# A change to a kernel

A Trainium2 kernel in Tile. Each change is traced through the code before it is run; then its result is given, and at the end why.

## The inputs

From the reference program:

~~~python
D_MODEL = 1024
BATCH = 1
SEQ = 1024
DEPTH = 1
PLE_DIM = 256
CONV_DIM = D_MODEL
CONV_K = 3
RET_HEADS = 8
RET_DK = D_MODEL // 16
RET_DV = 2 * RET_DK
QK_W = RET_HEADS * RET_DK
V_W = RET_HEADS * RET_DV
RET_CHUNK = 128
ROPE_BASE = 10000.0
N_GROUPS = 4
EXPERTS_PER_GROUP = 8
N_EXPERTS = N_GROUPS * EXPERTS_PER_GROUP
TOP_K_IN_GROUP = 2
D_EXPERT = D_MODEL // 2
MOE_BLOCK = 128
EPS = 1e-6
W_IN_WIDTHS = (CONV_DIM, CONV_DIM, CONV_DIM, QK_W, QK_W, V_W, V_W, D_MODEL, D_MODEL)
W_IN_TOTAL = sum(W_IN_WIDTHS)
kernel_name = 'hybrid_conv_retention_hmoe'
_drawn_inputs = setup_inputs
def setup_inputs(seed: int = 0) -> dict:
    key = jax.random.key(seed)
    ks = jax.random.split(key, 24)
    f32 = jnp.float32
    def nrm(k, shape, scale):
        return jax.random.normal(k, shape, f32) * scale
    def gain(k, shape):
        return 1.0 + 0.02 * jax.random.normal(k, shape, f32)
    L = DEPTH
    return {
        'x': nrm(ks[0], (BATCH, SEQ, D_MODEL), 1.0),
        'p': nrm(ks[1], (DEPTH, BATCH, SEQ, PLE_DIM), 1.0),
        'g_mix': gain(ks[2], (L, D_MODEL)),
        'w_in': nrm(ks[3], (L, D_MODEL, W_IN_TOTAL), D_MODEL ** -0.5),
        'conv_w': nrm(ks[4], (L, CONV_K, CONV_DIM), CONV_K ** -0.5),
        'g_ret': gain(ks[5], (L, V_W)),
        'w_out_conv': nrm(ks[6], (L, CONV_DIM, D_MODEL), CONV_DIM ** -0.5),
        'w_out_ret': nrm(ks[7], (L, V_W, D_MODEL), V_W ** -0.5),
        'w_o': nrm(ks[8], (L, D_MODEL, D_MODEL), D_MODEL ** -0.5),
        'g_moe': gain(ks[9], (L, D_MODEL)),
        'w_rg': nrm(ks[10], (L, D_MODEL, N_GROUPS), D_MODEL ** -0.5),
        'b_rg': nrm(ks[11], (L, N_GROUPS), 0.01),
        'w_re': nrm(ks[12], (L, D_MODEL, N_EXPERTS), D_MODEL ** -0.5),
        'b_re': nrm(ks[13], (L, N_EXPERTS), 0.01),
        'w_exp_gate': nrm(ks[14], (L, N_EXPERTS, D_MODEL, D_EXPERT), D_MODEL ** -0.5),
        'w_exp_up': nrm(ks[15], (L, N_EXPERTS, D_MODEL, D_EXPERT), D_MODEL ** -0.5),
        'w_exp_down': nrm(ks[16], (L, N_EXPERTS, D_EXPERT, D_MODEL), D_EXPERT ** -0.5),
        'g_ple_in': gain(ks[17], (L, D_MODEL)),
        'w_ple_gate': nrm(ks[18], (L, D_MODEL, D_MODEL), D_MODEL ** -0.5),
        'w_ple_proj': nrm(ks[19], (L, PLE_DIM, D_MODEL), PLE_DIM ** -0.5),
        'g_ple_post': gain(ks[20], (L, D_MODEL)),
        'g_final': gain(ks[21], (D_MODEL,)),
    }
def setup_inputs(seed=0):
    import zlib
    import numpy as np
    out = dict(_drawn_inputs(seed))
    spreads = {}
    factors = {'g_ret': 4.861,
     'b_rg': 19.622,
     'b_re': 12.433,
     'g_ple_in': 22.902,
     'g_ple_post': 23.034,
     'g_final': 7.538,
     'g_moe': 3.354}
    for name, (base, spread) in spreads.items():
        noise = np.random.default_rng([zlib.crc32(name.encode()), seed]).standard_normal(out[name].shape)
        drawn = base * np.exp(spread * noise) if base else spread * noise
        out[name] = __import__('jax').numpy.asarray(drawn.astype(out[name].dtype))
    for name, factor in factors.items():
        out[name] = (out[name] * factor).astype(out[name].dtype)
    return out
~~~

## The kernel

This version passes the check below. Parts that the changes do not touch are left out, as marked.

~~~python
from contextlib import ExitStack
import numpy as np
import concourse.bass as bass
import concourse.tile as tile
from concourse import mybir
from concourse.bass import ds
from concourse._compat import with_exitstack
F32 = mybir.dt.float32
F32R = mybir.dt.float32r
BF = mybir.dt.bfloat16
I32 = mybir.dt.int32
AF = mybir.ActivationFunctionType
OP = mybir.AluOpType
AX = mybir.AxisListType
PSUM = bass.MemoryType.PSUM
DRAM = bass.MemoryType.DRAM
S, D, NH, DK, DV = 1024, 1024, 8, 64, 128
NG, EG, NE, DE, PD = 4, 8, 32, 512, 256
HT = 512
EPS = 1e-6
OOB = 5000.0
CAP = 96
NX = 24
C_ID, C_TRI, C_ONE, C_IOTA = 0, 128, 256, 384
C_TOK, C_REV4, C_REV8, C_MH, C_IOX, C_KC, C_ALL = 512, 528, 532, 540, 541, 565, 576
C_CAUS, C_QD, C_KD, C_G, C_MIX = 576, 704, 1216, 1224, 1228
C_CS, C_N = 1228, 2252
# ... lines 28 to 41 left out
    lg = np.log1p(-np.exp2(-5.0 - np.arange(NH, dtype=np.float64)))
# ... lines 43 to 56 left out
def tile_kernel(ctx, tc, cst, x, p, g_mix, w_in, conv_w, g_ret, w_out_conv, w_out_ret, w_o, g_moe,
# ... lines 58 to 60 left out
    V, A, P, T, Y = nc.vector, nc.scalar, nc.gpsimd, nc.tensor, nc.sync
# ... lines 62 to 64 left out
    w_ple_gate, w_ple_proj = w_ple_gate[0], w_ple_proj[0]
    w_exp_gate, w_exp_up, w_exp_down = w_exp_gate[0], w_exp_up[0], w_exp_down[0]
    def row_bcast(src, n):
        return bass.AP(tensor=src.tensor, offset=src.offset, ap=[[0, 128], [1, n]])
    cons = ctx.enter_context(tc.tile_pool(name="cons", bufs=1, side="left"))
    big = ctx.enter_context(tc.tile_pool(name="big", bufs=8, side="left"))
    dram = ctx.enter_context(tc.tile_pool(name="dram", bufs=1, space=DRAM))
    wst = ExitStack()
    wp = wst.enter_context(tc.tile_pool(name="wp", bufs=3, side="left", reuse_waits="tile"))
    dst = ExitStack()
    wk = dst.enter_context(tc.tile_pool(name="wk", bufs=2, side="right", reuse_waits="tile"))
    ps = dst.enter_context(tc.tile_pool(name="ps", bufs=1, space=PSUM, reuse_waits="tile"))
    def bt(name, dt=F32R):
        return big.tile([128, 4096], dt, name=name, tag="big", bufs=8)
    def w2k(name, dt=F32):
        return wk.tile([128, 512], dt, name=name, tag="w2k", bufs=7)
    def w4k(name, dt=F32):
        return wk.tile([128, 1024], dt, name=name, tag="w4k", bufs=2)
    def acc(name):
        return ps.tile([128, 512], F32, name=name, tag="acc", bufs=3)
    def trp(name):
        return ps.tile([128, 4, 128], F32, name=name, tag="tr", bufs=1)
    cs = cons.tile([128, C_ALL], F32, name="cs")
    Y.dma_start(out=cs, in_=cst[:, 0:C_ALL])
    cm = wk.tile([128, C_MIX - C_ALL], F32, name="cm", bufs=1)
    Y.dma_start(out=cm, in_=cst[:, C_ALL:C_MIX])
    ident = cs[:, C_ID:C_ID + 128]
# ... lines 92 to 101 left out
    mh = cs[:, C_MH:C_MH + 1]
    iox = cs[:, C_IOX:C_IOX + NX]
    kcap = cs[:, C_KC:C_KC + 10]
    vr = wk.tile([48, 128], F32, name="vr", bufs=1)
    Y.dma_start(out=vr[0:8], in_=g_mix.rearrange("o (a b) -> (o a) b", b=128))
    Y.dma_start(out=vr[8:16], in_=g_ret.rearrange("o (a b) -> (o a) b", b=128))
    Y.dma_start(out=vr[16:40], in_=conv_w[0].rearrange("k (a b) -> (k a) b", b=128))
    Y.dma_start(out=vr[40:48], in_=g_ple_in.rearrange("o (a b) -> (o a) b", b=128))
    vt = cons.tile([128, 48], F32, name="vt")
# ... lines 111 to 114 left out
    wr = cons.tile([128, 8, 36], F32, name="wr")
    Y.dma_start(out=wr[:, :, 0:4], in_=w_rg[0].rearrange("(p k) n -> p k n", k=8))
    Y.dma_start(out=wr[:, :, 4:36], in_=w_re[0].rearrange("(p k) n -> p k n", k=8))
    br = cons.tile([128, 36], F32, name="br")
    Y.dma_start(out=br[:, 0:4], in_=row_bcast(b_rg, 4))
    Y.dma_start(out=br[:, 4:36], in_=row_bcast(b_re, 32))
    state = wk.tile([128, 4, 256], F32, name="state", bufs=1)
    V.memset(state, 0.0)
    carry = wk.tile([128, 8, 2], F32, name="carry", bufs=1)
    V.memset(carry, 0.0)
    rwt = cons.tile([128, 8, 2], F32, name="rwt")
    asg = cons.tile([128, 2, 8, 32], F32, name="asg")
    asum = wk.tile([128, 8, 32], F32, name="asum", bufs=1)
    rank = cons.tile([128, 2, 8], F32, name="rank")
    lst = cons.tile([CAP, 32], F32, name="lst")
    x2d = dram.tile([S, D], F32, name="x2d")
    h2d = dram.tile([S, D], F32, name="h2d")
    yd = dram.tile([2 * S, D], F32, name="yd")
    pled = dram.tile([S, D], F32, name="pled")
    def split(src, hi, lo):
        A.activation(hi, src, AF.Copy)
        V.tensor_tensor(lo, src, hi, op=OP.subtract)
    def mm3(o, lh, ll, rh, rl, start, stop, skip=False):
        T.matmul(o, lh, rh, start=start, stop=False, skip_group_check=skip)
        T.matmul(o, lh, rl, start=False, stop=False, skip_group_check=skip)
        T.matmul(o, ll, rh, start=False, stop=stop, skip_group_check=skip)
    def wchunk(src, k0, nk, c0, nn, name):
        raw = wp.tile([128, 1024], F32, name=name + "r", tag="raw", bufs=2)
        hl = wp.tile([128, 2, 1024], F32R, name=name + "s", tag="hl", bufs=3)
        Y.dma_start(out=raw.rearrange("p (k n) -> p k n", k=nk),
                    in_=src[k0 * 128:(k0 + nk) * 128, c0:c0 + nn].rearrange("(k p) n -> p k n", p=128))
        split(raw, hl[:, 0], hl[:, 1])
        return hl.rearrange("p s (k n) -> p s k n", k=nk)
    def rstd(ss, n, name):
        m = wk.tile([128, 8], F32, name=name, tag="sm", bufs=4)
        w = ss.shape[-1]
        V.tensor_scalar(m[:, :w], ss, 1.0 / n, EPS, op0=OP.mult, op1=OP.add)
        P.tensor_tensor(m[:, :w], m[:, :w], mh.to_broadcast([128, w]), op=OP.pow)
        return m[:, :w]
    def sumsq(src, name, pool=wk):
        s = pool.tile([128, 8], F32, name=name, tag="sm", bufs=4)
        j = pool.tile([128, 1024], BF, name=name + "j", tag="w2k", bufs=7)
        A.activation(j, src, AF.Square, accum_out=s[:, 0:1])
        return s[:, 0:1]
    def norm_T(hf):
        hh, hl_ = bt("hh"), bt("hl")
        hv = hh.rearrange("p (k t) -> p k t", k=8)
        lv = hl_.rearrange("p (k t) -> p k t", k=8)
        for t in range(4):
            xt = w4k("xt")
            Y.dma_start(out=xt, in_=x[(hf * 4 + t) * 128:(hf * 4 + t + 1) * 128])
            rs = rstd(sumsq(xt, "xss"), D, "xrs")
            V.tensor_scalar(xt, xt, rs, None, op0=OP.mult)
            for g in range(2):
                pt = trp("xtp")
                for j in range(4):
                    k = g * 4 + j
                    T.transpose(pt[:, j], xt[:, k * 128:(k + 1) * 128], ident)
                ht = w2k("ht")
                h4 = ht.rearrange("p (a b) -> p a b", a=4)
                V.tensor_tensor(h4, pt, gmix[:, g * 4:g * 4 + 4, None].to_broadcast([128, 4, 128]), op=OP.mult)
                sl = (slice(None), slice(g * 4, g * 4 + 4), slice(t * 128, (t + 1) * 128))
                split(h4, hv[sl], lv[sl])
        return hv, lv
    def fm(o, wc, f, hv, lv):
        for k in range(8):
            mm3(o, wc[:, 0, k, f * 128:(f + 1) * 128], wc[:, 1, k, f * 128:(f + 1) * 128], hv[:, k], lv[:, k],
                k == 0, k == 7)
    def qkv(hf, hv, lv):
        qk = bt("qk", F32).rearrange("p (s t n) -> p s t n", s=2, t=4)
        vv = bt("vv", F32).rearrange("p (t n) -> p t n", t=4)
        rt = wk.tile([128, 4, 2, 64], F32, name="rt", bufs=1)
        Y.dma_start(out=rt.rearrange("p t s d -> p (t s d)"),
                    in_=cst[:, C_CS + hf * 512:C_CS + hf * 512 + 512])
        cosT, sinT = rt[:, :, 0], rt[:, :, 1]
        for cc in range(8):
# ... lines 191 to 227 left out
    def retention(hf, c, qk, vv, oT):
# ... lines 229 to 241 left out
        sm = []
        for par in range(2):
            sp = ps.tile([128, 4, 128], F32, name="sp", tag="S", bufs=2)
# ... lines 245 to 248 left out
            V.tensor_tensor(sb, sp, caus[:, None, :].to_broadcast([128, 4, 128]), op=OP.mult)
            sm.append(sb)
        for b in range(2):
            op = ps.tile([128, 4, 128], F32, name="op", tag="o", bufs=1)
# ... lines 253 to 263 left out
            o_sb = w2k("osb").rearrange("p (a b) -> p a b", a=4)
            A.activation(o_sb, op, AF.Copy)
            sq = w2k("osq").rearrange("p (a b) -> p a b", a=4)
            A.activation(sq, op, AF.Square)
            ss = wk.tile([128, 8], F32, name="oss", tag="sm", bufs=4)
            V.tensor_reduce(ss[:, 0:4], sq, axis=AX.X, op=OP.add)
            rs = rstd(ss[:, 0:4], DV, "ors")
            V.tensor_tensor(o_sb, o_sb, rs[:, :, None].to_broadcast([128, 4, 128]), op=OP.mult)
            pt = trp("otp")
            for j in range(4):
                T.transpose(pt[:, j], o_sb[:, j], ident)
            A.activation(oT[:, 4 * b:4 * b + 4, c * 128:(c + 1) * 128], pt, AF.Copy)
        if last:
            return
        kv = ps.tile([128, 4, 128], F32, name="kv", tag="kv", bufs=1)
# ... lines 279 to 283 left out
        for par in range(2):
            r = slice(par * 64, par * 64 + 64)
            sv = state[r, :, par * 128:par * 128 + 128]
            V.tensor_tensor(sv, sv, kv[r], op=OP.add)
            V.tensor_tensor(sv, sv, Gd[r, :, None].to_broadcast([64, 4, 128]), op=OP.mult)
    def conv_ft(f, wu, wc_, wb, j, hv, lv, zh, zl):
        u = acc("u")
        fm(u, wu, j, hv, lv)
        us = w2k("us")
        A.activation(us, u, AF.Copy)
        c = acc("c")
        fm(c, wc_, j, hv, lv)
        cu = wk.tile([128, 514], F32, name="cu", tag="cu", bufs=2)
        P.tensor_copy(cu[:, 0:2], carry[:, f])
        V.tensor_tensor(cu[:, 2:514], c, us, op=OP.mult)
        P.tensor_copy(carry[:, f], cu[:, 512:514])
        cv = w2k("cv")
        V.tensor_scalar(cv, cu[:, 0:512], cw[:, f:f + 1], None, op0=OP.mult)
        V.scalar_tensor_tensor(cv, cu[:, 1:513], cw[:, 8 + f:9 + f], cv, op0=OP.mult, op1=OP.add)
        V.scalar_tensor_tensor(cv, cu[:, 2:514], cw[:, 16 + f:17 + f], cv, op0=OP.mult, op1=OP.add)
        b = acc("b")
        fm(b, wb, j, hv, lv)
        V.tensor_tensor(cv, b, cv, op=OP.mult)
        split(cv, zh[:, f], zl[:, f])
    def sg_ft(f, ws, hv, lv, oT, rh, rl):
        s = acc("s")
        fm(s, ws, 0, hv, lv)
        sig = w2k("sig")
        A.activation(sig, s, AF.Sigmoid)
        V.scalar_tensor_tensor(sig, s, gret[:, f:f + 1], sig, op0=OP.mult, op1=OP.mult)
        V.tensor_tensor(sig, sig, oT[:, f], op=OP.mult)
        split(sig, rh[:, f], rl[:, f])
    def mix_ft(f, hv, lv, zh, zl, rh, rl, mhv, mlv):
        tt = []
        for mcol, ysrc, ah, al in ((7168, w_out_ret, rh, rl), (6144, w_out_conv, zh, zl)):
# ... lines 319 to 326 left out
        V.tensor_tensor(tt[0], tt[0], tt[1], op=OP.add)
        split(tt[0], mhv[:, f], mlv[:, f])
    def out_proj(hf, mhv, mlv):
        x2 = bt("x2", F32).rearrange("p (t n) -> p t n", t=4)
        Y.dma_start(out=x2, in_=x[hf * 512:(hf + 1) * 512].rearrange("(t p) n -> p t n", p=128))
        for cc in range(4):
            a = [acc("oa"), acc("ob")]
            for kh in range(2):
                wc = wchunk(w_o, kh * 4, 4, cc * 256, 256, "wo")
                for t in range(4):
                    for k in range(4):
                        kk = kh * 4 + k
                        mm3(a[t // 2][:, (t % 2) * 256:(t % 2) * 256 + 256],
                            mhv[:, kk, t * 128:(t + 1) * 128], mlv[:, kk, t * 128:(t + 1) * 128],
                            wc[:, 0, k], wc[:, 1, k], kk == 0 and t % 2 == 0, kk == 7, True)
            for b in range(2):
                sl = x2[:, b * 2:b * 2 + 2, cc * 256:(cc + 1) * 256]
                V.tensor_tensor(sl, a[b].rearrange("p (t n) -> p t n", t=2), sl, op=OP.add)
        return x2
    def router(hf, x2, gm):
        lg = wk.tile([128, 4, 36], F32, name="lg", bufs=1)
        for t in range(4):
            gt = hf * 4 + t
            Y.dma_start(out=x2d[gt * 128:(gt + 1) * 128], in_=x2[:, t])
            rs = rstd(sumsq(x2[:, t], "x2s"), D, "x2r")
            h2 = w4k("h2")
            V.scalar_tensor_tensor(h2, x2[:, t], rs, gm, op0=OP.mult, op1=OP.mult)
            Y.dma_start(out=h2d[gt * 128:(gt + 1) * 128], in_=h2)
            h2v = h2.rearrange("p (a k) -> p k a", k=8)
            hTs = []
            for g in range(2):
                pt = trp("h2p")
                for j in range(4):
                    T.transpose(pt[:, j], h2v[:, g * 4 + j], ident)
                hT = w2k("h2T").rearrange("p (a b) -> p a b", a=4)
                A.activation(hT, pt, AF.Copy)
                hTs.append(hT)
            lp = ps.tile([128, 512], F32, name="lp", tag="kv", bufs=1)
            for k in range(8):
                T.matmul(lp[:, 0:36], hTs[k // 4][:, k % 4], wr[:, k], start=k == 0, stop=k == 7)
            V.tensor_tensor(lg[:, t], lp[:, 0:36], br, op=OP.add)
        def sm(shape, name):
            return wk.tile([128] + shape, F32, name=name, bufs=1)
# ... lines 370 to 372 left out
        V.tensor_reduce(gx, gl, axis=AX.X, op=OP.max)
        dg, g1, t1 = sm([4, 4], "dg"), sm([4, 4], "g1"), sm([4], "t1")
        V.tensor_tensor(dg, gl, gx[:, :, None].to_broadcast([128, 4, 4]), op=OP.subtract)
        V.tensor_scalar(g1, dg, 0.0, None, op0=OP.is_ge)
        V.tensor_tensor(g1, g1, rev4[:, None, :].to_broadcast([128, 4, 4]), op=OP.mult)
        V.tensor_reduce(t1, g1, axis=AX.X, op=OP.max)
        V.tensor_tensor(g1, g1, t1[:, :, None].to_broadcast([128, 4, 4]), op=OP.is_equal)
        el = sm([4, 4, 8], "el")
        V.tensor_tensor(el, lg[:, :, 4:36].rearrange("p t (g e) -> p t g e", g=4),
                        g1[:, :, :, None].to_broadcast([128, 4, 4, 8]), op=OP.mult)
        ei = sm([4, 8], "ei")
# ... lines 384 to 398 left out
        rp = ps.tile([128, 16, 32], F32, name="rp", tag="kv", bufs=1)
        for t in range(4):
            gt = hf * 4 + t
            for u in range(gt + 1):
                T.matmul(rp[:, t], ones if u < gt else tri, asum[:, u], start=u == 0, stop=u == gt)
        rsel = sm([2, 4, 32], "rsel")
        for s in range(2):
            V.tensor_tensor(rsel[:, s], asg[:, s, h4], rp[:, 0:4], op=OP.mult)
        V.tensor_reduce(rank[:, :, h4], rsel, axis=AX.X, op=OP.add)
        lp2 = ps.tile([128, 512], F32, name="lp2", tag="kv", bufs=1)
# ... lines 409 to 424 left out
        V.tensor_reduce(gw, dg, axis=AX.X, op=OP.add)
# ... lines 426 to 428 left out
        V.tensor_scalar(dn, e2, 1.0, None, op0=OP.add)
        V.tensor_tensor(dn, dn, gw, op=OP.mult)
        V.reciprocal(rwt[:, h4, 0], dn)
        V.tensor_tensor(rwt[:, h4, 1], rwt[:, h4, 0], e2, op=OP.mult)
    ple = {}
    def ple_load():
        raw, rows = bt("pr", F32), bt("prow", F32)
        Y.dma_start(out=raw[:, 0:2048].rearrange("p (t n) -> p t n", t=8),
                    in_=p.rearrange("(t p) n -> p t n", p=128))
        Y.dma_start(out=raw[:, 2048:4096].rearrange("p (k n) -> p k n", k=2),
                    in_=w_ple_proj.rearrange("(k p) n -> p k n", p=128))
        Y.dma_start(out=rows[:, 0:1024], in_=row_bcast(g_ple_post, 1024))
        ple.update(raw=raw, rows=rows)
    def ple_rest():
        raw, rows = ple["raw"], ple["rows"]
        hi, lo = bt("ph"), bt("pl")
        split(raw[:, 2048:4096], hi[:, 2048:4096], lo[:, 2048:4096])
        pv = raw[:, 0:2048].rearrange("p (t n) -> p t n", t=8)
        for k in range(2):
            for g in range(2):
                pt = trp("pTp")
                for j in range(4):
                    T.transpose(pt[:, j], pv[:, g * 4 + j, k * 128:(k + 1) * 128], ident)
                c0 = k * 1024 + g * 512
                split(pt.rearrange("p a b -> p (a b)"), hi[:, c0:c0 + 512], lo[:, c0:c0 + 512])
        for t in range(8):
            a = [acc("pa"), acc("pb")]
            s = wk.tile([128, 8], F32, name="pss", tag="sm", bufs=4)
            for b in range(2):
                for k in range(2):
                    l0, r0 = k * 1024 + t * 128, 2048 + k * 1024 + b * 512
                    mm3(a[b], hi[:, l0:l0 + 128], lo[:, l0:l0 + 128], hi[:, r0:r0 + 512], lo[:, r0:r0 + 512],
                        k == 0, k == 1)
                j = w2k("pj", BF)
                A.activation(j[:, 0:512], a[b], AF.Square, accum_out=s[:, b:b + 1])
            V.tensor_tensor(s[:, 2:3], s[:, 0:1], s[:, 1:2], op=OP.add)
            rs = rstd(s[:, 2:3], D, "prs")
            po = w4k("po")
            for b in range(2):
                V.scalar_tensor_tensor(po[:, b * 512:(b + 1) * 512], a[b], rs, rows[:, b * 512:(b + 1) * 512],
                                       op0=OP.mult, op1=OP.mult)
            Y.dma_start(out=pled[t * 128:(t + 1) * 128], in_=po)
    wsrc = {0: (w_exp_gate, 8), 1: (w_exp_up, 8), 2: (w_exp_down, 4)}
    def wview(e, w):
        src, k = wsrc[w]
        return src[e].rearrange("(p k) n -> p (k n)", k=k)
    def prefetch0():
        r = []
        for w in range(2):
            raw = bt("raw0", F32)
            Y.dma_start(out=raw, in_=wview(0, w))
            r.append(raw)
        return r
    hT = norm_T(0)
    late = None
    for hf in range(2):
        hv, lv = hT
        qk, vv = qkv(hf, hv, lv)
        if late is not None:
            router(0, *late)
        oT = bt("oT", F32).rearrange("p (f t) -> p f t", f=8)
        zh, zl = (bt(n).rearrange("p (f t) -> p f t", f=8) for n in ("zh", "zl"))
        for c in range(4):
            retention(hf, c, qk, vv, oT)
            for f in (2 * c, 2 * c + 1):
                wu = wchunk(w_in, 0, 8, f * 128, 128, "wu")
# ... lines 495 to 500 left out
        mhv, mlv = (bt(n).rearrange("p (f t) -> p f t", f=8) for n in ("mh", "ml"))
# ... lines 502 to 505 left out
        gm = w4k("gm")
        Y.dma_start(out=gm, in_=row_bcast(g_moe, 1024))
        x2 = out_proj(hf, mhv, mlv)
        late = (x2, gm)
    ple_load()
    pre = prefetch0()
    router(1, *late)
    ple_rest()
    if 'x2' in dbg:
        for t in range(8):
            xx = w4k("xx")
            Y.dma_start(out=xx, in_=x2d[t * 128:(t + 1) * 128])
            Y.dma_start(out=dbg['x2'][t * 128:(t + 1) * 128], in_=xx)
        Y.dma_start(out=dbg['lst'], in_=lst)
        Y.dma_start(out=dbg['rwt'], in_=rwt)
        Y.dma_start(out=dbg['rank'], in_=rank)
    fl = cons.tile([128, 16], F32, name="fl")
    bid = cons.tile([128, 16], F32, name="bid")
    pos = cons.tile([128, 16], F32, name="pos")
    ebt = cons.tile([128, NX], F32, name="ebt")
    nxi = cons.tile([128, 1], I32, name="nxi")
    def extra_blocks():
        def sm(shape, name):
            t = w2k(name)[0:shape[0], 0:int(np.prod(shape[1:]))]
            return t.rearrange("p (a b) -> p a b", a=shape[1]) if len(shape) == 3 else t
# ... lines 531 to 535 left out
        V.tensor_reduce(fl, cmp_, axis=AX.X, op=OP.add)
        V.scalar_tensor_tensor(pos, fl, -float(CAP), rk, op0=OP.mult, op1=OP.add)
        cp = ps.tile([128, 512], F32, name="xp0", tag="kv", bufs=1)
# ... lines 539 to 545 left out
        V.tensor_reduce(ex, c7, axis=AX.X, op=OP.add)
        sp = ps.tile([128, 512], F32, name="xp1", tag="kv", bufs=1)
# ... lines 548 to 556 left out
        V.tensor_reduce(bid, sel, axis=AX.X, op=OP.add)
        V.tensor_tensor(bid, bid, fl, op=OP.add)
        has = sm([128, 16], "xhas")
        V.tensor_scalar(has, fl, 0.5, None, op0=OP.is_gt)
        V.tensor_tensor(bid, bid, has, op=OP.mult)
        V.tensor_scalar(bid, bid, -1.0, None, op0=OP.add)
        ep = ps.tile([128, 512], F32, name="xp2", tag="kv", bufs=1)
# ... lines 564 to 569 left out
        bp = ps.tile([128, 512], F32, name="xp3", tag="kv", bufs=1)
# ... lines 571 to 578 left out
    mr = mst.enter_context(tc.tile_pool(name="mr", bufs=4, side="left", reuse_waits="tile"))
    mw = mst.enter_context(tc.tile_pool(name="mw", bufs=1, side="right", reuse_waits="tile"))
    mp = mst.enter_context(tc.tile_pool(name="mp", bufs=1, space=PSUM, reuse_waits="tile"))
    fi = mw.tile([CAP, 2, 32], F32, name="fi")
    ii = cons.tile([CAP, 2, 32], I32, name="ii")
    def rows_to_index(src, ga, sc):
        V.tensor_scalar(sc, src, 0.5, OOB + 1.0, op0=OP.is_lt, op1=OP.mult)
        V.scalar_tensor_tensor(sc, src, -1.0, sc, op0=OP.add, op1=OP.add)
        V.tensor_scalar(ga, sc, float(S), -float(S), op0=OP.is_ge, op1=OP.mult)
        V.tensor_tensor(ga, ga, sc, op=OP.add)
# ... lines 589 to 591 left out
    for i in range(2):
        g = mw.tile([CAP, 1024], F32, name=f"xg{i}")
        P.memset(g, 0.0)
        xgs.append(g)
    def gather(e):
        g = xgs[e % 2]
        P.indirect_dma_start(out=g, out_offset=None, in_=h2d,
                             in_offset=bass.IndirectOffsetOnAxis(ap=ii[:, 0, e:e + 1], axis=0),
                             bounds_check=S - 1, oob_is_err=False)
        return g
    def wexp(e, w):
        hi, lo = bt("eh"), bt("el")
        v = wview(e, w)
        for h in range(2):
            sl = slice(h * 2048, h * 2048 + 2048)
            if e == 0 and w < 2:
                split(pre[w][:, sl], hi[:, sl], lo[:, sl])
            else:
                raw = mr.tile([128, 2048], F32, name="mraw", tag="mraw", bufs=4)
# ... lines 611 to 614 left out
    def expert_x(e):
        gv = gather(e).rearrange("t (a k) -> t k a", k=8)
        xh = mw.tile([128, 8, CAP], F32R, name="xh", tag="xh", bufs=2)
        xl = mw.tile([128, 8, CAP], F32R, name="xl", tag="xl", bufs=2)
        for g in range(2):
            pt = mp.tile([128, 4, CAP], F32, name="xp", tag="xp", bufs=2)
            for j in range(4):
                T.transpose(pt[:, j], gv[:, g * 4 + j], ident[0:CAP, 0:CAP])
            split(pt, xh[:, g * 4:g * 4 + 4], xl[:, g * 4:g * 4 + 4])
        return xh, xl
    def expert_in(e, xt):
        xh, xl = xt
        pp = []
        for w in range(2):
            wh, wl = wexp(e, w)
            o = mp.tile([CAP, 512], F32, name="gu"[w], tag="gu"[w], bufs=1)
# ... lines 631 to 633 left out
        sg = mw.tile([CAP, 512], F32, name="sg")
        A.activation(sg, pp[0], AF.Silu)
        hd = mw.tile([CAP, 512], F32, name="hd")
        V.tensor_tensor(hd, pp[1], sg, op=OP.mult)
        return hd
    def expert_hT(hd):
        hv = hd.rearrange("t (a k) -> t k a", k=4)
        pt = mp.tile([128, 4, CAP], F32, name="hp", tag="hp", bufs=1)
        for j in range(4):
            T.transpose(pt[:, j], hv[:, j], ident[0:CAP, 0:CAP])
        th = mw.tile([128, 4, CAP], F32R, name="th")
        tl = mw.tile([128, 4, CAP], F32R, name="tl")
        split(pt, th, tl)
        return th, tl
    def expert_out(e, ht):
        th, tl = ht
        wh, wl = wexp(e, 2)
        yt = mw.tile([CAP, 1024], F32, name="yt", bufs=2)
        for b in range(2):
            o = mp.tile([CAP, 512], F32, name="y", tag="y", bufs=2)
            for k in range(4):
                mm3(o, th[:, k], tl[:, k], wh[:, k, b * 512:(b + 1) * 512], wl[:, k, b * 512:(b + 1) * 512],
                    k == 0, k == 3)
            A.activation(yt[:, b * 512:(b + 1) * 512], o, AF.Copy)
        P.indirect_dma_start(out=yd, out_offset=bass.IndirectOffsetOnAxis(ap=ii[:, 1, e:e + 1], axis=0),
                             in_=yt, in_offset=None, bounds_check=2 * S - 1, oob_is_err=False)
# ... lines 660 to 662 left out
        hd = expert_in(e, xt)
# ... lines 664 to 669 left out
    wg = []
    for c in range(2):
        hi, lo = bt("fh"), bt("fl")
        for h in range(2):
            raw = mr.tile([128, 2048], F32, name="mraw", tag="mraw", bufs=4)
# ... lines 675 to 680 left out
    ctr = cons.tile([128, 1], F32, name="ctr")
    V.memset(ctr, 0.0)
    n_extra = nc.values_load(nxi[0:1, 0:1], min_val=0, max_val=NX - 1)
    with tc.For_i(0, n_extra, 1):
        with tc.tile_pool(name="lw", bufs=1, side="right") as lw, \
                tc.tile_pool(name="lp", bufs=1, space=PSUM) as lp:
            eq = lw.tile([128, NX], F32, name="leq")
            ef = lw.tile([128, 1], F32, name="lef")
            ei = lw.tile([128, 1], I32, name="lei")
# ... lines 690 to 695 left out
            for w in range(3):
                src, k = wsrc[w]
                raw = bt("lraw", F32)
                Y.dma_start(out=raw, in_=src[ds(ev, 1)].rearrange("o (p k) n -> p (o k n)", k=k))
                ws.append(raw.rearrange("p (k n) -> p k n", k=k))
            lp1 = lp.tile([128, 512], F32, name="lps", bufs=1)
            lid = lw.tile([128, 16], F32, name="lid")
# ... lines 703 to 705 left out
            for i in range(16):
                oh1 = lw.tile([128, CAP], F32, name="loh", bufs=2)
                V.tensor_scalar(oh1, iota[:, 0:CAP], pos[:, i:i + 1], None, op0=OP.is_equal)
                T.matmul(lp1[0:CAP, 0:1], oh1, lid[:, i:i + 1], start=i == 0, stop=i == 15)
            ll = lw.tile([CAP, 1], F32, name="ll")
            lf = lw.tile([CAP, 2], F32, name="lf")
            li = lw.tile([CAP, 2], I32, name="li")
# ... lines 713 to 715 left out
            xg = lw.tile([CAP, 1024], F32, name="lxg")
# ... lines 717 to 721 left out
            xt = lw.tile([128, 8, CAP], F32, name="lxt")
            for g in range(2):
                pt = lp.tile([128, 4, CAP], F32, name="lpt", bufs=2)
# ... lines 725 to 728 left out
            for w in range(2):
                o = lp.tile([CAP, 512], F32, name="lg" + "gu"[w], bufs=1)
# ... lines 731 to 733 left out
            hd = lw.tile([CAP, 512], F32, name="lhd")
# ... lines 735 to 737 left out
            pt = lp.tile([128, 4, CAP], F32, name="lpt", bufs=2)
            for j in range(4):
                T.transpose(pt[:, j], hv[:, j], ident[0:CAP, 0:CAP])
            th = lw.tile([128, 4, CAP], F32, name="lth")
            A.activation(th, pt, AF.Copy)
            yt = lw.tile([CAP, 1024], F32, name="lyt")
            for b in range(2):
                o = lp.tile([CAP, 512], F32, name="ly", bufs=1)
# ... lines 746 to 751 left out
    fw = ctx.enter_context(tc.tile_pool(name="fw", bufs=2, side="right", reuse_waits="tile"))
    fp = ctx.enter_context(tc.tile_pool(name="fp", bufs=1, space=PSUM, reuse_waits="tile"))
    gf = fw.tile([128, 1024], F32, name="gf", bufs=1)
    Y.dma_start(out=gf, in_=row_bcast(g_final, 1024))
    def frstd(src, name):
        s = fw.tile([128, 2], F32, name=name, bufs=2)
        j = fw.tile([128, 1024], BF, name=name + "j", bufs=1)
        A.activation(j, src, AF.Square, accum_out=s[:, 0:1])
        V.tensor_scalar(s[:, 0:1], s[:, 0:1], 1.0 / D, EPS, op0=OP.mult, op1=OP.add)
        P.tensor_tensor(s[:, 1:2], s[:, 0:1], mh, op=OP.pow)
        return s[:, 1:2]
    def fin_head(t):
        sl = slice(t * 128, (t + 1) * 128)
        ft = bt("ft", F32).rearrange("p (s n) -> p s n", s=4)
        Y.dma_start(out=ft[:, 0], in_=x2d[sl])
        Y.dma_start(out=ft[:, 3], in_=pled[sl])
        Y.dma_start(out=ft[:, 1], in_=yd[t * 128:(t + 1) * 128])
        Y.dma_start(out=ft[:, 2], in_=yd[S + t * 128:S + (t + 1) * 128])
        for s in range(2):
            V.scalar_tensor_tensor(ft[:, 0], ft[:, 1 + s], rwt[:, t, s:s + 1], ft[:, 0], op0=OP.mult, op1=OP.add)
        rs = frstd(ft[:, 0], "f1")
        V.tensor_scalar(ft[:, 1], ft[:, 0], rs, None, op0=OP.mult)
        th = fw.tile([128, 8, 128], F32R, name="fth")
        tl = fw.tile([128, 8, 128], F32R, name="ftl")
        for g in range(2):
            pt = fp.tile([128, 4, 128], F32, name="fpt", bufs=2)
            for j in range(4):
                k = g * 4 + j
                T.transpose(pt[:, j], ft[:, 1, k * 128:(k + 1) * 128], ident)
            h4 = fw.tile([128, 4, 128], F32, name="fh4")
            V.tensor_tensor(h4, pt, gpin[:, g * 4:g * 4 + 4, None].to_broadcast([128, 4, 128]), op=OP.mult)
            split(h4, th[:, g * 4:g * 4 + 4], tl[:, g * 4:g * 4 + 4])
        return ft, th, tl
    def fin_tail(t, hd):
        ft, th, tl = hd
        for c in range(2):
            o = fp.tile([128, 512], F32, name="fo", bufs=4)
            for k in range(8):
                mm3(o, th[:, k], tl[:, k], wg[c][0][:, k], wg[c][1][:, k], k == 0, k == 7)
            cc = slice(c * 512, (c + 1) * 512)
            A.activation(ft[:, 2, cc], o, AF.Sigmoid)
            V.tensor_tensor(ft[:, 2, cc], ft[:, 2, cc], ft[:, 3, cc], op=OP.mult)
            V.tensor_tensor(ft[:, 0, cc], ft[:, 0, cc], ft[:, 2, cc], op=OP.add)
        rs = frstd(ft[:, 0], "f2")
        V.scalar_tensor_tensor(ft[:, 1], ft[:, 0], rs, gf, op0=OP.mult, op1=OP.mult)
        Y.dma_start(out=out[t * 128:(t + 1) * 128], in_=ft[:, 1])
    hd = fin_head(0)
    for t in range(8):
        nx = fin_head(t + 1) if t < 7 else None
        fin_tail(t, hd)
        hd = nx
_INS = ['x', 'p', 'g_mix', 'w_in', 'conv_w', 'g_ret', 'w_out_conv', 'w_out_ret', 'w_o', 'g_moe', 'w_rg', 'b_rg',
        'w_re', 'b_re', 'w_exp_gate', 'w_exp_up', 'w_exp_down', 'g_ple_in', 'w_ple_gate', 'w_ple_proj',
        'g_ple_post', 'g_final']
def kernel(**inputs):
# ... lines 807 to 810 left out
    args.append(nc.dram_tensor("consts_dram", (128, C_N), F32, kind="ExternalInput").ap())
    for name in _INS:
        a = np.ascontiguousarray(inputs[name])
        arrays[f"in_{name}_dram"] = a
        args.append(nc.dram_tensor(f"in_{name}_dram", a.shape, mybir.dt.from_np(a.dtype),
                                   kind="ExternalInput").ap())
    args.append(nc.dram_tensor("out_0_dram", (1, S, D), F32, kind="ExternalOutput").ap())
# ... lines 818 to 822 left out
~~~

## The check

Each version is built for the chip and then run in the instruction-level simulator with its race detector on. The run must end, and the outputs must be finite and agree with the reference within bounds. A version can fail by a data race, a semaphore race, a deadlock, NaN or inf, wrong values, a read of memory that it has not written, or a refusal by the build. The simulator fills memory that was never written with NaN and refuses most reads of bytes that still belong to an earlier tile. Tile gives a tile its slot at its first write; tiles of one tag take their slots in the order in which the code first writes them, while other ready work may be reordered; a deadlock over slots is found when the kernel is built.

## Change 1, to the kernel above

~~~diff
--- before.py
+++ after.py
@@ -77,7 +77,7 @@
     def bt(name, dt=F32R):
         return big.tile([128, 4096], dt, name=name, tag="big", bufs=8)
     def w2k(name, dt=F32):
-        return wk.tile([128, 512], dt, name=name, tag="w2k", bufs=7)
+        return wk.tile([128, 512], dt, name=name, tag="w2k", bufs=6)
     def w4k(name, dt=F32):
         return wk.tile([128, 1024], dt, name=name, tag="w4k", bufs=2)
     def acc(name):
@@ -130,7 +130,6 @@
     x2d = dram.tile([S, D], F32, name="x2d")
     h2d = dram.tile([S, D], F32, name="h2d")
     yd = dram.tile([2 * S, D], F32, name="yd")
-    pled = dram.tile([S, D], F32, name="pled")
     def split(src, hi, lo):
         A.activation(hi, src, AF.Copy)
         V.tensor_tensor(lo, src, hi, op=OP.subtract)
@@ -153,7 +152,7 @@
         return m[:, :w]
     def sumsq(src, name, pool=wk):
         s = pool.tile([128, 8], F32, name=name, tag="sm", bufs=4)
-        j = pool.tile([128, 1024], BF, name=name + "j", tag="w2k", bufs=7)
+        j = pool.tile([128, 1024], BF, name=name + "j", tag="w2k", bufs=6)
         A.activation(j, src, AF.Square, accum_out=s[:, 0:1])
         return s[:, 0:1]
     def norm_T(hf):
@@ -248,6 +247,7 @@
             sb = w2k("sb").rearrange("p (a b) -> p a b", a=4)
             V.tensor_tensor(sb, sp, caus[:, None, :].to_broadcast([128, 4, 128]), op=OP.mult)
             sm.append(sb)
+        osb = []
         for b in range(2):
             op = ps.tile([128, 4, 128], F32, name="op", tag="o", bufs=1)
             n = 0
@@ -261,7 +261,7 @@
                     T.matmul(op[:, (a_ % 2) * 2:(a_ % 2) * 2 + 2], qt[:, a_],
                              state[:, a_].rearrange("p (u v) -> p u v", u=2), start=False, stop=True,
                              skip_group_check=True)
-            o_sb = w2k("osb").rearrange("p (a b) -> p a b", a=4)
+            o_sb = wk.tile([128, 512], F32, name="osb", bufs=2).rearrange("p (a b) -> p a b", a=4)
             A.activation(o_sb, op, AF.Copy)
             sq = w2k("osq").rearrange("p (a b) -> p a b", a=4)
             A.activation(sq, op, AF.Square)
@@ -269,12 +269,15 @@
             V.tensor_reduce(ss[:, 0:4], sq, axis=AX.X, op=OP.add)
             rs = rstd(ss[:, 0:4], DV, "ors")
             V.tensor_tensor(o_sb, o_sb, rs[:, :, None].to_broadcast([128, 4, 128]), op=OP.mult)
-            pt = trp("otp")
-            for j in range(4):
-                T.transpose(pt[:, j], o_sb[:, j], ident)
-            A.activation(oT[:, 4 * b:4 * b + 4, c * 128:(c + 1) * 128], pt, AF.Copy)
+            osb.append(o_sb)
+        def turn():
+            for b in range(2):
+                pt = trp("otp")
+                for j in range(4):
+                    T.transpose(pt[:, j], osb[b][:, j], ident)
+                A.activation(oT[:, 4 * b:4 * b + 4, c * 128:(c + 1) * 128], pt, AF.Copy)
         if last:
-            return
+            return turn
         kv = ps.tile([128, 4, 128], F32, name="kv", tag="kv", bufs=1)
         for a_ in range(4):
             for par in range(2):
@@ -286,6 +289,7 @@
             sv = state[r, :, par * 128:par * 128 + 128]
             V.tensor_tensor(sv, sv, kv[r], op=OP.add)
             V.tensor_tensor(sv, sv, Gd[r, :, None].to_broadcast([64, 4, 128]), op=OP.mult)
+        return turn
     def conv_ft(f, wu, wc_, wb, j, hv, lv, zh, zl):
         u = acc("u")
         fm(u, wu, j, hv, lv)
@@ -328,6 +332,7 @@
         split(tt[0], mhv[:, f], mlv[:, f])
     def out_proj(hf, mhv, mlv):
         x2 = bt("x2", F32).rearrange("p (t n) -> p t n", t=4)
+        ss = wk.tile([128, 4, 4], F32, name="x2ss", bufs=2)
         Y.dma_start(out=x2, in_=x[hf * 512:(hf + 1) * 512].rearrange("(t p) n -> p t n", p=128))
         for cc in range(4):
             a = [acc("oa"), acc("ob")]
@@ -342,29 +347,38 @@
             for b in range(2):
                 sl = x2[:, b * 2:b * 2 + 2, cc * 256:(cc + 1) * 256]
                 V.tensor_tensor(sl, a[b].rearrange("p (t n) -> p t n", t=2), sl, op=OP.add)
-        return x2
-    def router(hf, x2, gm):
+                for t in (2 * b, 2 * b + 1):
+                    j = wk.tile([128, 256], BF, name="x2j", bufs=1)
+                    A.activation(j, x2[:, t, cc * 256:(cc + 1) * 256], AF.Square, accum_out=ss[:, t, cc:cc + 1])
+            if hf == 1:
+                prefetch(cc)
+        return x2, ss
+    def router(hf, x2, ss, gm):
         lg = wk.tile([128, 4, 36], F32, name="lg", bufs=1)
+        st = wk.tile([128, 8], F32, name="x2t", tag="sm", bufs=4)
+        V.tensor_reduce(st[:, 0:4], ss, axis=AX.X, op=OP.add)
+        rs = rstd(st[:, 0:4], D, "x2r")
+        h2 = bt("h2", F32).rearrange("p (t n) -> p t n", t=4)
+        lp = ps.tile([128, 4, 128], F32, name="lp", tag="kv", bufs=1)
         for t in range(4):
             gt = hf * 4 + t
-            Y.dma_start(out=x2d[gt * 128:(gt + 1) * 128], in_=x2[:, t])
-            rs = rstd(sumsq(x2[:, t], "x2s"), D, "x2r")
-            h2 = w4k("h2")
-            V.scalar_tensor_tensor(h2, x2[:, t], rs, gm, op0=OP.mult, op1=OP.mult)
-            Y.dma_start(out=h2d[gt * 128:(gt + 1) * 128], in_=h2)
-            h2v = h2.rearrange("p (a k) -> p k a", k=8)
-            hTs = []
+            V.scalar_tensor_tensor(h2[:, t], x2[:, t], rs[:, t:t + 1], gm, op0=OP.mult, op1=OP.mult)
+            Y.dma_start(out=h2d[gt * 128:(gt + 1) * 128], in_=h2[:, t])
+            h2v = h2[:, t].rearrange("p (a k) -> p k a", k=8)
             for g in range(2):
-                pt = trp("h2p")
+                pt = trp("h2p") if g == 0 else ps.tile([128, 4, 128], F32, name="h2q", tag="o", bufs=1)
                 for j in range(4):
                     T.transpose(pt[:, j], h2v[:, g * 4 + j], ident)
                 hT = w2k("h2T").rearrange("p (a b) -> p a b", a=4)
-                A.activation(hT, pt, AF.Copy)
-                hTs.append(hT)
-            lp = ps.tile([128, 512], F32, name="lp", tag="kv", bufs=1)
-            for k in range(8):
-                T.matmul(lp[:, 0:36], hTs[k // 4][:, k % 4], wr[:, k], start=k == 0, stop=k == 7)
-            V.tensor_tensor(lg[:, t], lp[:, 0:36], br, op=OP.add)
+                if g == 0:
+                    A.activation(hT, pt, AF.Copy)
+                else:
+                    V.tensor_copy(hT, pt)
+                for j in range(4):
+                    k = g * 4 + j
+                    T.matmul(lp[:, t, 0:36], hT[:, j], wr[:, k], start=k == 0, stop=k == 7)
+        V.tensor_tensor(lg, lp[:, :, 0:36], br[:, None, :].to_broadcast([128, 4, 36]), op=OP.add)
+        Y.dma_start(out=x2d[hf * 512:(hf + 1) * 512].rearrange("(t p) n -> p t n", p=128), in_=x2)
         def sm(shape, name):
             return wk.tile([128] + shape, F32, name=name, bufs=1)
         h4 = slice(hf * 4, hf * 4 + 4)
@@ -377,7 +391,7 @@
         V.tensor_tensor(g1, g1, rev4[:, None, :].to_broadcast([128, 4, 4]), op=OP.mult)
         V.tensor_reduce(t1, g1, axis=AX.X, op=OP.max)
         V.tensor_tensor(g1, g1, t1[:, :, None].to_broadcast([128, 4, 4]), op=OP.is_equal)
-        el = sm([4, 4, 8], "el")
+        el = w2k("el")[:, 0:128].rearrange("p (t g e) -> p t g e", t=4, g=4)
         V.tensor_tensor(el, lg[:, :, 4:36].rearrange("p t (g e) -> p t g e", g=4),
                         g1[:, :, :, None].to_broadcast([128, 4, 4, 8]), op=OP.mult)
         ei = sm([4, 8], "ei")
@@ -401,7 +415,7 @@
             gt = hf * 4 + t
             for u in range(gt + 1):
                 T.matmul(rp[:, t], ones if u < gt else tri, asum[:, u], start=u == 0, stop=u == gt)
-        rsel = sm([2, 4, 32], "rsel")
+        rsel = w2k("rsel")[:, 0:256].rearrange("p (s t e) -> p s t e", s=2, t=4)
         for s in range(2):
             V.tensor_tensor(rsel[:, s], asg[:, s, h4], rp[:, 0:4], op=OP.mult)
         V.tensor_reduce(rank[:, :, h4], rsel, axis=AX.X, op=OP.add)
@@ -430,55 +444,17 @@
         V.tensor_tensor(dn, dn, gw, op=OP.mult)
         V.reciprocal(rwt[:, h4, 0], dn)
         V.tensor_tensor(rwt[:, h4, 1], rwt[:, h4, 0], e2, op=OP.mult)
-    ple = {}
-    def ple_load():
-        raw, rows = bt("pr", F32), bt("prow", F32)
-        Y.dma_start(out=raw[:, 0:2048].rearrange("p (t n) -> p t n", t=8),
-                    in_=p.rearrange("(t p) n -> p t n", p=128))
-        Y.dma_start(out=raw[:, 2048:4096].rearrange("p (k n) -> p k n", k=2),
-                    in_=w_ple_proj.rearrange("(k p) n -> p k n", p=128))
-        Y.dma_start(out=rows[:, 0:1024], in_=row_bcast(g_ple_post, 1024))
-        ple.update(raw=raw, rows=rows)
-    def ple_rest():
-        raw, rows = ple["raw"], ple["rows"]
-        hi, lo = bt("ph"), bt("pl")
-        split(raw[:, 2048:4096], hi[:, 2048:4096], lo[:, 2048:4096])
-        pv = raw[:, 0:2048].rearrange("p (t n) -> p t n", t=8)
-        for k in range(2):
-            for g in range(2):
-                pt = trp("pTp")
-                for j in range(4):
-                    T.transpose(pt[:, j], pv[:, g * 4 + j, k * 128:(k + 1) * 128], ident)
-                c0 = k * 1024 + g * 512
-                split(pt.rearrange("p a b -> p (a b)"), hi[:, c0:c0 + 512], lo[:, c0:c0 + 512])
-        for t in range(8):
-            a = [acc("pa"), acc("pb")]
-            s = wk.tile([128, 8], F32, name="pss", tag="sm", bufs=4)
-            for b in range(2):
-                for k in range(2):
-                    l0, r0 = k * 1024 + t * 128, 2048 + k * 1024 + b * 512
-                    mm3(a[b], hi[:, l0:l0 + 128], lo[:, l0:l0 + 128], hi[:, r0:r0 + 512], lo[:, r0:r0 + 512],
-                        k == 0, k == 1)
-                j = w2k("pj", BF)
-                A.activation(j[:, 0:512], a[b], AF.Square, accum_out=s[:, b:b + 1])
-            V.tensor_tensor(s[:, 2:3], s[:, 0:1], s[:, 1:2], op=OP.add)
-            rs = rstd(s[:, 2:3], D, "prs")
-            po = w4k("po")
-            for b in range(2):
-                V.scalar_tensor_tensor(po[:, b * 512:(b + 1) * 512], a[b], rs, rows[:, b * 512:(b + 1) * 512],
-                                       op0=OP.mult, op1=OP.mult)
-            Y.dma_start(out=pled[t * 128:(t + 1) * 128], in_=po)
     wsrc = {0: (w_exp_gate, 8), 1: (w_exp_up, 8), 2: (w_exp_down, 4)}
     def wview(e, w):
         src, k = wsrc[w]
         return src[e].rearrange("(p k) n -> p (k n)", k=k)
-    def prefetch0():
-        r = []
-        for w in range(2):
-            raw = bt("raw0", F32)
-            Y.dma_start(out=raw, in_=wview(0, w))
-            r.append(raw)
-        return r
+    pre = {}
+    def prefetch(i):
+        e, w = divmod(i, 3)
+        pre[e, w] = bt("raw0", F32)
+        for h in range(2):
+            sl = slice(h * 2048, h * 2048 + 2048)
+            Y.dma_start(out=pre[e, w][:, sl], in_=wview(e, w)[:, sl])
     hT = norm_T(0)
     late = None
     for hf in range(2):
@@ -489,8 +465,10 @@
         oT = bt("oT", F32).rearrange("p (f t) -> p f t", f=8)
         zh, zl = (bt(n).rearrange("p (f t) -> p f t", f=8) for n in ("zh", "zl"))
         for c in range(4):
-            retention(hf, c, qk, vv, oT)
+            turn = retention(hf, c, qk, vv, oT)
             for f in (2 * c, 2 * c + 1):
+                if f % 2:
+                    turn()
                 wu = wchunk(w_in, 0, 8, f * 128, 128, "wu")
                 wcg = wchunk(w_in, 0, 8, 1024 + f * 128, 128, "wc")
                 wb = wchunk(w_in, 0, 8, 2048 + f * 128, 128, "wb")
@@ -505,12 +483,9 @@
             hT = norm_T(1)
         gm = w4k("gm")
         Y.dma_start(out=gm, in_=row_bcast(g_moe, 1024))
-        x2 = out_proj(hf, mhv, mlv)
-        late = (x2, gm)
-    ple_load()
-    pre = prefetch0()
+        x2, ss = out_proj(hf, mhv, mlv)
+        late = (x2, ss, gm)
     router(1, *late)
-    ple_rest()
     if 'x2' in dbg:
         for t in range(8):
             xx = w4k("xx")
@@ -604,8 +579,8 @@
         v = wview(e, w)
         for h in range(2):
             sl = slice(h * 2048, h * 2048 + 2048)
-            if e == 0 and w < 2:
-                split(pre[w][:, sl], hi[:, sl], lo[:, sl])
+            if (e, w) in pre:
+                split(pre[e, w][:, sl], hi[:, sl], lo[:, sl])
             else:
                 raw = mr.tile([128, 2048], F32, name="mraw", tag="mraw", bufs=4)
                 Y.dma_start(out=raw, in_=v[:, sl])
@@ -667,6 +642,19 @@
             expert_out(e - 1, ht)
         ht = expert_hT(hd)
     expert_out(NE - 1, ht)
+    pv = mr.tile([128, 8, 256], F32, name="pv", tag="mraw", bufs=4)
+    Y.dma_start(out=pv, in_=p.rearrange("(t p) n -> p t n", p=128))
+    wv = mr.tile([128, 2048], F32, name="wv", tag="mraw", bufs=4)
+    Y.dma_start(out=wv.rearrange("p (k n) -> p k n", k=2), in_=w_ple_proj.rearrange("(k p) n -> p k n", p=128))
+    wpl, ppl = bt("wpl"), bt("ppl")
+    split(wv, wpl[:, 0:2048], wpl[:, 2048:4096])
+    for k in range(2):
+        for g in range(2):
+            pt = mp.tile([128, 4, 128], F32, name="pTp", tag="pTp", bufs=1)
+            for j in range(4):
+                T.transpose(pt[:, j], pv[:, g * 4 + j, k * 128:(k + 1) * 128], ident)
+            c0 = k * 1024 + g * 512
+            split(pt.rearrange("p a b -> p (a b)"), ppl[:, c0:c0 + 512], ppl[:, 2048 + c0:2048 + c0 + 512])
     wg = []
     for c in range(2):
         hi, lo = bt("fh"), bt("fl")
@@ -695,7 +683,7 @@
             ws = []
             for w in range(3):
                 src, k = wsrc[w]
-                raw = bt("lraw", F32)
+                raw = lw.tile([128, 4096], F32, name="lrw") if w == 2 else bt("lraw", F32)
                 Y.dma_start(out=raw, in_=src[ds(ev, 1)].rearrange("o (p k) n -> p (o k n)", k=k))
                 ws.append(raw.rearrange("p (k n) -> p k n", k=k))
             lp1 = lp.tile([128, 512], F32, name="lps", bufs=1)
@@ -752,19 +740,38 @@
     fw = ctx.enter_context(tc.tile_pool(name="fw", bufs=2, side="right", reuse_waits="tile"))
     fp = ctx.enter_context(tc.tile_pool(name="fp", bufs=1, space=PSUM, reuse_waits="tile"))
     gf = fw.tile([128, 1024], F32, name="gf", bufs=1)
-    Y.dma_start(out=gf, in_=row_bcast(g_final, 1024))
+    gp = fw.tile([128, 1024], F32, name="gp", bufs=1)
+    Y.dma_start(out=gp, in_=row_bcast(g_ple_post, 1024))
     def frstd(src, name):
         s = fw.tile([128, 2], F32, name=name, bufs=2)
-        j = fw.tile([128, 1024], BF, name=name + "j", bufs=1)
+        j = fw.tile([128, 1024], BF, name="f1j", bufs=1)
         A.activation(j, src, AF.Square, accum_out=s[:, 0:1])
         V.tensor_scalar(s[:, 0:1], s[:, 0:1], 1.0 / D, EPS, op0=OP.mult, op1=OP.add)
         P.tensor_tensor(s[:, 1:2], s[:, 0:1], mh, op=OP.pow)
         return s[:, 1:2]
+    pls = []
+    def ple(t):
+        if t % 4 == 0:
+            pls.append(bt("ple", F32).rearrange("p (t n) -> p t n", t=4))
+        a = [fp.tile([128, 512], F32, name="pa", bufs=2) for _ in range(2)]
+        s = fw.tile([128, 2], F32, name="pss", bufs=2)
+        for b in range(2):
+            for k in range(2):
+                l0, r0 = k * 1024 + t * 128, k * 1024 + b * 512
+                mm3(a[b], ppl[:, l0:l0 + 128], ppl[:, 2048 + l0:2048 + l0 + 128],
+                    wpl[:, r0:r0 + 512], wpl[:, 2048 + r0:2048 + r0 + 512], k == 0, k == 1)
+            j = fw.tile([128, 1024], BF, name="f1j", bufs=1)
+            A.activation(j[:, 0:512], a[b], AF.Square, accum_out=s[:, b:b + 1])
+        V.tensor_tensor(s[:, 0:1], s[:, 0:1], s[:, 1:2], op=OP.add)
+        V.tensor_scalar(s[:, 0:1], s[:, 0:1], 1.0 / D, EPS, op0=OP.mult, op1=OP.add)
+        P.tensor_tensor(s[:, 1:2], s[:, 0:1], mh, op=OP.pow)
+        for b in range(2):
+            V.scalar_tensor_tensor(pls[-1][:, t % 4, b * 512:(b + 1) * 512], a[b], s[:, 1:2],
+                                   gp[:, b * 512:(b + 1) * 512], op0=OP.mult, op1=OP.mult)
     def fin_head(t):
         sl = slice(t * 128, (t + 1) * 128)
-        ft = bt("ft", F32).rearrange("p (s n) -> p s n", s=4)
+        ft = fw.tile([128, 3, 1024], F32, name="ft", bufs=3)
         Y.dma_start(out=ft[:, 0], in_=x2d[sl])
-        Y.dma_start(out=ft[:, 3], in_=pled[sl])
         Y.dma_start(out=ft[:, 1], in_=yd[t * 128:(t + 1) * 128])
         Y.dma_start(out=ft[:, 2], in_=yd[S + t * 128:S + (t + 1) * 128])
         for s in range(2):
@@ -790,16 +797,19 @@
                 mm3(o, th[:, k], tl[:, k], wg[c][0][:, k], wg[c][1][:, k], k == 0, k == 7)
             cc = slice(c * 512, (c + 1) * 512)
             A.activation(ft[:, 2, cc], o, AF.Sigmoid)
-            V.tensor_tensor(ft[:, 2, cc], ft[:, 2, cc], ft[:, 3, cc], op=OP.mult)
+            V.tensor_tensor(ft[:, 2, cc], ft[:, 2, cc], pls[t // 4][:, t % 4, cc], op=OP.mult)
             V.tensor_tensor(ft[:, 0, cc], ft[:, 0, cc], ft[:, 2, cc], op=OP.add)
         rs = frstd(ft[:, 0], "f2")
         V.scalar_tensor_tensor(ft[:, 1], ft[:, 0], rs, gf, op0=OP.mult, op1=OP.mult)
         Y.dma_start(out=out[t * 128:(t + 1) * 128], in_=ft[:, 1])
     hd = fin_head(0)
+    Y.dma_start(out=gf, in_=row_bcast(g_final, 1024))
+    nx = fin_head(1)
     for t in range(8):
-        nx = fin_head(t + 1) if t < 7 else None
+        ple(t)
+    for t in range(8):
         fin_tail(t, hd)
-        hd = nx
+        hd, nx = nx, (fin_head(t + 2) if t < 6 else None)
 _INS = ['x', 'p', 'g_mix', 'w_in', 'conv_w', 'g_ret', 'w_out_conv', 'w_out_ret', 'w_o', 'g_moe', 'w_rg', 'b_rg',
         'w_re', 'b_re', 'w_exp_gate', 'w_exp_up', 'w_exp_down', 'g_ple_in', 'w_ple_gate', 'w_ple_proj',
         'g_ple_post', 'g_final']
~~~

### Trace

1. The diff, in order.
 - `w2k` and the `sumsq` scratch go from 7 slots to 6; the DRAM tile `pled` goes.
 - `retention`: `osb` gets its own tag (2 slots); its transposes (tag `tr`) move into a returned `turn`, called at odd `f`.
 - `out_proj`: new `x2ss` and `x2j`, Square sums per 256 columns; in half 1 a `prefetch(cc)` into `big`.
 - `router`: one `rstd` per half, `h2` in `big`, one `lp` bank (tag `kv`) for four tiles, `h2q` in tag `o`, `el` and `rsel` in `w2k`, one `x2d` DMA.
 - `ple_load`, `ple_rest` and `prefetch0` go; `pre` becomes a dict read by `wexp`.
 - After the experts: `pv`, `wv` (`mraw`), `wpl`, `ppl` (`big`), `pTp` (`mp`).
 - Loop: the third weight goes to `lw`.
 - Tail: `gp`, `ple(t)`, `ft` in `fw`, heads run two ahead.

2. Fewer `w2k` slots: can a tile wait for a slot that only a later tile frees? In `retention` the old code held `osb` and `osq` together besides whatever X tiles span that point, so X+2 fitted in 7. With `osb` gone the need is X+1, which fits in 6. In `conv_ft`, `us` and `cv` are short. In `router`, `hT` tiles die after four matmuls each, then `el` and `rsel` follow. `extra_blocks` takes many names from `w2k`, and its lines are partly left out; the printed ones show `cmp_`, `c7`, `ex`, `sel`, `has` with staggered lives. Nothing printed holds seven together; a remainder of doubt stays there.

3. `turn`: is `oT` complete when read, and is `osb` overwritten early? For c=0, `osb` b=0 and b=1 take both slots; `turn()` runs at f=1, before c=1 writes its `osb`. For c=3 it runs at f=7. Both exits return it: `if last: return turn` and the final `return turn`. `sg_ft` reads `oT[:, f]` over all 512 token columns, so it can only follow all four chunks; its call is in left-out lines, but the loop tail comes after f=7. Each call has its own `osb` and `c`, so no late binding. Closed.

4. Statistics: does the reduction read an unwritten cell of `ss`? Writes are `ss[:, t, cc:cc + 1]` for b=0 (t=0,1), b=1 (t=2,3), cc=0..3: all 16. Each Square reads the slice of `x2` that the VectorE add for the same b just wrote, so Tile orders it. `V.tensor_reduce(st[:, 0:4], ss, axis=AX.X...)` sums over cc, and `rs[:, t:t + 1]` is the scalar for tile t. `x2ss` has 2 slots for 2 halves.

5. `lp`: four groups share one 2 KiB bank. Does a later start flag destroy an earlier sum? Group t writes columns t*128 to t*128+35, k=0..3 with g=0, k=4..7 with g=1, stop at k=7, and only then does t+1 start. The Trainium skill (PSUM page) states that the first matmul clears the bits of the bank, not its data, so finished columns survive. An interleaving would do harm, but Tile keeps queue order between TensorE accesses to one bank. The VectorE add reads `lp[:, :, 0:36]` after all of them; `br` broadcasts to [128, 4, 36]. `rp` takes `kv` after that read. `h2q` on tag `o` (1 slot) alternates with `trp` and is consumed by `V.tensor_copy`, legal from PSUM to SBUF.

6. `big`, 8 slots. Half 1 entry: `hh`, `hl`, `qk`, `vv`, `x2` and `h2` are 6, with `mh`, `ml` finishing as `out_proj` ends: 8. `oT`, `zh`, `zl` follow the release of those and of `x2`, `h2`, whose last readers precede them. End of half 1: `mh`, `ml`, `x2`, four `raw0` = 7, then `h2` = 8; the normalised input and conv/retention tiles are read last by `mix_ft`, earlier. Nothing circular.

7. `prefetch(i)`: i=0..3 gives (0,0), (0,1), (0,2), (1,0). `wview` yields [128, 4096] in all three kinds. `wexp` tests `(e, w) in pre` and splits the same halves. During `expert_in(0)` four `raw0` plus two `eh`/`el` pairs make 8; finished raws free further slots. `expert_in(1)` does not depend on (0,2), so no cycle.

8. PLE preparation: `pTp` adds one bank to `mp`: g 1, u 1, xp 2, hp 1, y 2, pTp 1 = 8, just full. `pv` is 8*256*4 = 8192 bytes, equal to the `mraw` size. `ppl` columns: c0 + j*128 = k*1024 + (4g+j)*128, read at `k * 1024 + t * 128`; low halves at +2048. `wpl` is read at k*1024 + b*512, as loaded. Indices agree.

9. Loop: `wpl`, `ppl` and four `fh`/`fl` are 6 live; two `lraw` make 8; the third goes to `lw` (16 KiB). With the expert PSUM pool still open the old `lp` could not have fitted (7+6 banks), so those pools are closed there. Space: 128 KiB plus about 7 plus about 32. Closed.

10. Tail: `big` holds 6 plus two `ple` = 8. PSUM: fpt 2, pa 2, fo 4 = 8. `fw` in bytes: gf 4096, gp 4096, f1j 2048, ft 36864, fth 8192, ftl 8192, fh4 4096, small 192 = 67776; with big 131072 and visible `cons` about 6720 it is 205568 of about 212,800. Fits.

11. Tail order: heads 0, 1; t=0 runs tail 0, then head 2 as third `ft`, with `fth` slot 0 free after tail 0. t=6 leaves `hd` = head 7 and `nx` None; t=7 uses head 7. `gf` is loaded before the first tail, `gp` before `ple`. `pls[t // 4][:, t % 4, cc]` is written by `ple(t)` for all eight t. `f1j` is one common name and size. `scalar_tensor_tensor` takes one PSUM input.

12. Space in the first phase: removed 2048 + 512 + 1024; added 4096 (`osb`), 128, 512: growth 1152 bytes. The printed tiles come to roughly 210960 of about 212,800, and part of `wk` sits in left-out lines, so the total cannot be formed. This is a possible refusal, not a shown one.

13. Weighing: no race, unwritten read or wrong index was found. The riskiest new access is the shared `lp` bank, closed by the sequential groups with `start=k == 0, stop=k == 7` and queue order. Remaining doubts are the SBUF total and slot use in the left-out part of `extra_blocks`. The expectation is a pass.

Verdict before the run: it passes the check (chance of passing: 77 in 100).

### Result

The version passed the check.

## Why change 1 passed

A near version deadlocked:

~~~text
DeadlockException: Deadlock detected!
Tile lraw_13277 (needed by I-13242, BassTileLoopBlock from kernel.py::672) is waiting for a slot of tag 'big' of pool 'big' (bufs=8); only 6 of that tag's slots are held (by fh_13203, fh_13213, fl_13204, fl_13214, ppl_13172, wpl_13171), but this control-flow block can't start until as many are free as its body uses.
If the tiles on a line above must be live at the same time, raise bufs= for their tag or give some of them another tag.
  line 828, in kernel: with tile.TileContext(nc) as tc:
~~~

From that version to this one:

~~~diff
--- before.py
+++ after.py
@@ -684,5 +684,5 @@
             for w in range(3):
                 src, k = wsrc[w]
-                raw = bt("lraw", F32)
+                raw = lw.tile([128, 4096], F32, name="lrw") if w == 2 else bt("lraw", F32)
                 Y.dma_start(out=raw, in_=src[ds(ev, 1)].rearrange("o (p k) n -> p (o k n)", k=k))
                 ws.append(raw.rearrange("p (k n) -> p k n", k=k))
~~~

The place most easily broken is tag `big`, `bufs=8`, at the runtime loop. The change puts `wpl` and `ppl` ahead of the loop. `ple` reads them after it, just as `fin_tail` reads the two `fh`/`fl` pairs after it, so six slots stay held right across the loop and cannot be freed before it.

The rule comes from the message: the block "can't start until as many are free as its body uses". The near version takes all three weights with `bt("lraw", F32)`. That needs 6 + 3 = 9 slots, with only two free, and the message lists exactly the six holders.

This version keeps `lw.tile([128, 4096], F32, name="lrw") if w == 2 else bt("lraw", F32)`, so the body uses two `big` slots: 6 + 2 = 8. The third weight costs 16384 bytes per partition in `lw` instead. The earlier passing kernel was safe with three `lraw` tiles because only the four `fh`/`fl` tiles spanned its loop: 4 + 3 = 7.

The near version stopped at build, so it left no program to run. The tail then fits as well: two `ple` tiles take the slots that the loop released.

On a chip. No chip run of this version is shown, and a pass in the simulator leaves that open.

The trace in hindsight. The forecast was right. Step 9 decided it: "two `lraw` make 8; the third goes to `lw`", which is the count that the near version misses by one. It did not state that a control-flow block needs all the slots that its body newly takes free before it starts; the message supplies that.

Recounted: PSUM 8 banks in `mp` and 8 in the tail, 205568 bytes in the tail, growth of 1152 bytes in the first phase.

The result settles the doubts left open in steps 2 and 12: the `w2k` slots in `extra_blocks` and the first-phase SBUF total. Steps 2, 6, 7 and 9 rested partly on left-out lines, for other `w2k` users, `rh`/`rl`, the expert order and the closing of the expert pools. Step 13 named the `lp` bank as the riskiest place instead of the loop.

To carry over. When a change makes tiles live across a runtime loop, add those held tiles to every further slot of the same tag that the loop body takes, and compare the sum with `bufs`, because the block starts only when all the slots that its body newly takes are free.
